# Reworked schedule of both feed-forward halves: start-up DMA queues, norm statistics, input-combination steps and first block-weight load

A Trainium2 kernel in Tile, reviewed for correctness before it was run.

## The reference

~~~python
import math
import jax, jax.numpy as jnp
from jax import lax
import numpy as np
D_MODEL = 1024
BATCH = 1
SEQ = 512
DEPTH = 1
D_MIX = D_MODEL
HGRN_W = D_MIX // 2
CONV_W = D_MIX - HGRN_W
HGRN_HEADS = 4
HGRN_DV = HGRN_W // HGRN_HEADS
HGRN_DK = 128
HGRN_F = HGRN_HEADS * HGRN_DK
CONV_GROUPS = 8
CONV_K = 3
CHUNK = 64
MEM_LEN = 256
MEM_HEADS = 4
MEM_HD = D_MODEL // MEM_HEADS
D_FF = int(math.ceil(8 * D_MODEL / 3 / 256) * 256)
EPS = 1e-6
IN_COLS = 3 * HGRN_F // HGRN_F * 0 + HGRN_F + HGRN_F + HGRN_W + HGRN_W + 3 * CONV_W
kernel_name = "hybrid_hgrn2_shortconv_macaron_memxattn"
def rms_norm(x, g):
    xf = x.astype(jnp.float32)
    y = xf * lax.rsqrt(jnp.mean(xf * xf, axis=-1, keepdims=True) + EPS)
    return (y * g.astype(jnp.float32)).astype(x.dtype)
def swiglu(h, w_gate, w_up, w_down):
    return (jax.nn.silu(h @ w_gate) * (h @ w_up)) @ w_down
def hgrn2_chunkwise(q, k, v, logf):
    b_, s_, h_, dk = q.shape
    dv = v.shape[-1]
    n = s_ // CHUNK
    def to_chunks(t):
        return t.astype(jnp.float32).reshape(b_, n, CHUNK, h_, t.shape[-1]).transpose(1, 0, 3, 2, 4)
    qc, kc, vc, lc = to_chunks(q), to_chunks(k), to_chunks(v), to_chunks(logf)
    bc = jnp.cumsum(lc, axis=-2)
    causal = jnp.tril(jnp.ones((CHUNK, CHUNK), dtype=bool))[None, None, :, :, None]
    def step(state, inp):
        qi, ki, vi, bi = inp
        diff = bi[:, :, :, None, :] - bi[:, :, None, :, :]
        decay = jnp.exp(jnp.where(causal, diff, -jnp.inf))
        scores = jnp.einsum('bhtk,bhsk,bhtsk->bhts', qi, ki, decay)
        o = jnp.einsum('bhts,bhsv->bhtv', scores, vi) + \
            jnp.einsum('bhtk,bhkv->bhtv', qi * jnp.exp(bi), state)
        b_last = bi[:, :, -1:, :]
        new_state = jnp.exp(b_last[:, :, 0, :])[..., None] * state + \
            jnp.einsum('bhsk,bhsv->bhkv', ki * jnp.exp(b_last - bi), vi)
        return new_state, o
    s0 = jnp.zeros((b_, h_, dk, dv), jnp.float32)
    _, o = lax.scan(step, s0, (qc, kc, vc, bc))
    return o.transpose(1, 0, 3, 2, 4).reshape(b_, s_, h_, dv)
def causal_depthwise_conv(u, w):
    s_ = u.shape[1]
    up = jnp.pad(u, ((0, 0), (CONV_K - 1, 0), (0, 0)))
    return sum(w[:, j] * up[:, j:j + s_, :] for j in range(CONV_K))
def setup_inputs(seed: int = 0) -> dict:
    key = jax.random.key(seed)
    ks = jax.random.split(key, 24)
    L = DEPTH
    def w(k, shape, fan_in):
        return jax.random.normal(k, shape, jnp.float32) * fan_in ** -0.5
    def gain(k, shape):
        return 1.0 + 0.02 * jax.random.normal(k, shape, jnp.float32)
    return {
        "x": jax.random.normal(ks[0], (BATCH, SEQ, D_MODEL), jnp.float32),
        "mem": jax.random.normal(ks[1], (BATCH, MEM_LEN, D_MODEL), jnp.float32),
        "ffn1_norm": gain(ks[2], (L, D_MODEL)),
        "ffn1_gate": w(ks[3], (L, D_MODEL, D_FF), D_MODEL),
        "ffn1_up": w(ks[4], (L, D_MODEL, D_FF), D_MODEL),
        "ffn1_down": w(ks[5], (L, D_FF, D_MODEL), D_FF),
        "mix_norm": gain(ks[6], (L, D_MODEL)),
        "w_in": w(ks[7], (L, D_MODEL, IN_COLS), D_MODEL),
        "lb_param": 0.1 * jax.random.normal(ks[8], (L + 1, HGRN_F), jnp.float32),
        "hgrn_out_norm": gain(ks[9], (L, HGRN_W)),
        "conv_w": w(ks[10], (L, CONV_W, CONV_K), CONV_K),
        "w_out": w(ks[11], (L, D_MIX, D_MODEL), D_MIX),
        "xattn_norm": gain(ks[12], (L, D_MODEL)),
        "mem_norm": gain(ks[13], (L, D_MODEL)),
        "w_q_mem": w(ks[14], (L, D_MODEL, D_MODEL), D_MODEL),
        "w_kv_mem": w(ks[15], (L, D_MODEL, 2 * D_MODEL), D_MODEL),
        "w_o_mem": w(ks[16], (L, D_MODEL, D_MODEL), D_MODEL),
        "ffn2_norm": gain(ks[17], (L, D_MODEL)),
        "ffn2_gate": w(ks[18], (L, D_MODEL, D_FF), D_MODEL),
        "ffn2_up": w(ks[19], (L, D_MODEL, D_FF), D_MODEL),
        "ffn2_down": w(ks[20], (L, D_FF, D_MODEL), D_FF),
        "final_norm": gain(ks[21], (D_MODEL,)),
    }
def reference(x, mem, ffn1_norm, ffn1_gate, ffn1_up, ffn1_down, mix_norm, w_in,
              lb_param, hgrn_out_norm, conv_w, w_out, xattn_norm, mem_norm,
              w_q_mem, w_kv_mem, w_o_mem, ffn2_norm, ffn2_gate, ffn2_up,
              ffn2_down, final_norm):
    b_, s_, _ = x.shape
    lb_all = jnp.cumsum(jax.nn.softmax(lb_param.astype(jnp.float32), axis=0), axis=0)
    for l in range(DEPTH):
        x = x + 0.5 * swiglu(rms_norm(x, ffn1_norm[l]), ffn1_gate[l], ffn1_up[l], ffn1_down[l])
        h = rms_norm(x, mix_norm[l])
        z = h @ w_in[l]
        o1 = HGRN_F; o2 = o1 + HGRN_F; o3 = o2 + HGRN_W; o4 = o3 + HGRN_W
        o5 = o4 + CONV_W; o6 = o5 + CONV_W
        zq, zf, zi, zg = z[..., :o1], z[..., o1:o2], z[..., o2:o3], z[..., o3:o4]
        zb, zc, zu = z[..., o4:o5], z[..., o5:o6], z[..., o6:]
        lb = lb_all[l]
        f = lb + (1.0 - lb) * jax.nn.sigmoid(zf.astype(jnp.float32))
        logf = jnp.log(f)
        kk = 1.0 - f
        q = jax.nn.silu(zq.astype(jnp.float32)) * HGRN_DK ** -0.5
        shp_k = (b_, s_, HGRN_HEADS, HGRN_DK)
        o_h = hgrn2_chunkwise(q.reshape(shp_k), kk.reshape(shp_k),
                              zi.reshape(b_, s_, HGRN_HEADS, HGRN_DV), logf.reshape(shp_k))
        g_h = hgrn_out_norm[l].astype(jnp.float32).reshape(HGRN_HEADS, HGRN_DV)
        o_h = o_h * lax.rsqrt(jnp.mean(o_h * o_h, axis=-1, keepdims=True) + EPS) * g_h
        y_hgrn = (o_h.reshape(b_, s_, HGRN_W) * jax.nn.silu(zg.astype(jnp.float32))).astype(x.dtype)
        y_conv = zb * causal_depthwise_conv(zc * zu, conv_w[l])
        x = x + jnp.concatenate([y_hgrn, y_conv.astype(x.dtype)], axis=-1) @ w_out[l]
        hq = rms_norm(x, xattn_norm[l])
        mn = rms_norm(mem, mem_norm[l])
        qm = (hq @ w_q_mem[l]).reshape(b_, s_, MEM_HEADS, MEM_HD)
        kv = mn @ w_kv_mem[l]
        km = kv[..., :D_MODEL].reshape(b_, MEM_LEN, MEM_HEADS, MEM_HD)
        vm = kv[..., D_MODEL:].reshape(b_, MEM_LEN, MEM_HEADS, MEM_HD)
        sc = jnp.einsum('bshd,bmhd->bhsm', qm.astype(jnp.float32), km.astype(jnp.float32)) * MEM_HD ** -0.5
        p = jax.nn.softmax(sc, axis=-1)
        att = jnp.einsum('bhsm,bmhd->bshd', p, vm.astype(jnp.float32)).astype(x.dtype)
        x = x + att.reshape(b_, s_, D_MODEL) @ w_o_mem[l]
        x = x + 0.5 * swiglu(rms_norm(x, ffn2_norm[l]), ffn2_gate[l], ffn2_up[l], ffn2_down[l])
    return rms_norm(x, final_norm)
_drawn_inputs = setup_inputs
def setup_inputs(seed=0):
    import zlib
    import numpy as np
    out = dict(_drawn_inputs(seed))
    spreads = {}
    factors = {'ffn1_norm': 5.09,
     'lb_param': 8.0,
     'hgrn_out_norm': 8.0,
     'xattn_norm': 8.0,
     'mem_norm': 8.0,
     'ffn2_norm': 8.0,
     'final_norm': 2.744}
    for name, (base, spread) in spreads.items():
        noise = np.random.default_rng([zlib.crc32(name.encode()), seed]).standard_normal(out[name].shape)
        drawn = base * np.exp(spread * noise) if base else spread * noise
        out[name] = __import__('jax').numpy.asarray(drawn.astype(out[name].dtype))
    for name, factor in factors.items():
        out[name] = (out[name] * factor).astype(out[name].dtype)
    return out
~~~

## The kernel before

This version passed the check below.

Parts that the change does not touch are left out, as marked.

~~~python
import math
from contextlib import ExitStack
import concourse.bass as bass
import concourse.tile as tile
from concourse import mybir
from concourse._compat import with_exitstack
F32 = mybir.dt.float32
F32R = mybir.dt.float32r
U8 = mybir.dt.uint8
AF = mybir.ActivationFunctionType
ALU = mybir.AluOpType
AX = mybir.AxisListType
P = 128
D = 1024
S = 512
MEM = 256
FF = 2816
KT = D // P
FT = FF // P
NH = 4
TT = S // P
MT = MEM // P
MH = 4
EPS = 1e-6
QSCALE = 128 ** -0.5
SCSCALE = (D // MH) ** -0.5
LEVELS = [1, 2, 4, 8, 16, 32, 64]
V_FFN1, V_MIX, V_XATT, V_MEM, V_FFN2, V_FIN = 0, 8, 16, 24, 32, 40
V_HG, V_CONV, V_LB = 48, 52, 64
NV = 72
@with_exitstack
def decoder_layer(ctx: ExitStack, tc: tile.TileContext, xT, memT, vecs, masks, ident_d,
                  w1, w1d, w_in, w_i, w_out, w_q, w_k, w_v, w_o, w2, w2d, gfin, out):
    nc = tc.nc
    const = ctx.enter_context(tc.tile_pool(name="const", bufs=1))
    xpool = ctx.enter_context(tc.tile_pool(name="xpool", bufs=KT))
    wpool = ctx.enter_context(tc.tile_pool(name="wpool", bufs=3))
    tmp = ctx.enter_context(tc.tile_pool(name="tmp", bufs=2))
    sm = ctx.enter_context(tc.tile_pool(name="sm", bufs=2))
    psp = ctx.enter_context(tc.tile_pool(name="psp", bufs=8, space=bass.MemoryType.PSUM))
    def bank(name):
        return psp.tile([P, 512], F32, tag="ps", name=name)
    def r32(ap):
        return ap.bitcast(F32)
    inv_d = const.tile([P, 1], F32, name="inv_d")
    nc.vector.memset(inv_d, 1.0 / D)
    ones = const.tile([P, P], F32, name="ones")
    nc.vector.memset(ones, 1.0)
    mhalf = const.tile([P, 16], F32, name="mhalf")
    nc.vector.memset(mhalf, -0.5)
    ones_r = const.tile([P, P], F32R, name="ones_r")
    nc.vector.tensor_copy(ones_r, ones)
    early = const.tile([P, 1], F32, name="early")
# ... lines 54 to 57 left out
    vec = const.tile([P, V_LB], F32, name="vec")
    nc.scalar.dma_start(vec, vecs[:, :V_LB])
    ident = const.tile([P, P], F32, name="ident")
    msk = const.tile([P, len(LEVELS), 2, 64], U8, name="msk")
    lbv_w = const.tile([P, 32], F32, name="lbv")
    lbv = lbv_w[:, :2 * NH].rearrange("p (r h) -> p r h", r=2)
    xall = xpool.tile([P, KT, S], F32, tag="x", name="xall", bufs=1)
    x = [xall[:, k] for k in range(KT)]
    n_unit = [0]
    def weights(src, shape):
        n = n_unit[0]
        n_unit[0] += 1
        raw = wpool.tile([P, 1024], F32, tag="raw", name=f"raw{n}")
        hi, lo = (wpool.tile([P, 1024], F32R, tag=t, name=f"{t}{n}") for t in ("whi", "wlo"))
        a, b = shape
        w = a * b
        c = slice(0, w)
        if len(src.shape) == 3:
            nc.sync.dma_start(raw[:, c].rearrange("p (a b) -> p a b", a=src.shape[1]), src)
        else:
            nc.sync.dma_start(raw[:, c], src)
        nc.scalar.activation(hi[:, c], raw[:, c], AF.Copy)
        nc.vector.tensor_tensor(lo[:, c], raw[:, c], r32(hi[:, c]), ALU.subtract)
        v = lambda t: t[:, c].rearrange("p (a b) -> p a b", b=b)
        return v(hi), v(lo)
    def mm3(out, wh, wl, xh, xl, first, last):
        nc.tensor.matmul(out, lhsT=wh, rhs=xh, start=first, stop=False)
        nc.tensor.matmul(out, lhsT=wh, rhs=xl, start=False, stop=False)
        nc.tensor.matmul(out, lhsT=wl, rhs=xh, start=False, stop=last)
# ... lines 87 to 90 left out
    class Norm:
        def __init__(self, name, n):
            self.name, self.n, self.acc = name, n, None
        def add(self, t):
            sq = tmp.tile([P, self.n], F32, tag="sq", name=f"sq_{self.name}")
            nc.scalar.activation(sq, t, AF.Square)
            if self.acc is None:
                self.acc = sm.tile([P, self.n], F32, tag=f"acc{self.n}", name=f"acc_{self.name}", bufs=1)
                nc.vector.tensor_copy(self.acc, sq)
            else:
                nc.vector.tensor_tensor(self.acc, self.acc, sq, ALU.add)
        def tokens(self):
            nt = self.n // P
# ... lines 104 to 107 left out
            rs = sm.tile([P, nt], F32, tag="rs", name=f"rs_{self.name}")
            nc.vector.tensor_scalar(rs, ps[:, :nt], EPS, None, op0=ALU.add)
            rst = sm.tile([P, nt], F32, tag="rst", name=f"rst_{self.name}")
            nc.gpsimd.tensor_tensor(rst, rs, mhalf[:, :nt], ALU.pow)
            hi = sm.tile([P, nt], F32R, tag="rsh", name=f"rsh_{self.name}")
            nc.vector.tensor_copy(hi, rst)
            lo = sm.tile([P, nt], F32, tag="rsl", name=f"rsl_{self.name}")
            nc.vector.tensor_tensor(lo, rst, r32(hi), ALU.subtract)
            self.dg = []
            for n, part in enumerate((r32(hi), lo)):
                dg = tmp.tile([P, nt, P], F32R, tag="t2", name=f"dg{n}_{self.name}")
                nc.vector.tensor_tensor(dg, ident.unsqueeze(1).broadcast_to([P, nt, P]),
                                        part.unsqueeze(2).broadcast_to([P, nt, P]), ALU.mult)
                self.dg.append(dg.rearrange("p c t -> p (c t)"))
            return rst
        def rows(self):
# ... lines 124 to 126 left out
            bc = sm.tile([P, self.n], F32, tag=f"rsb{self.n}", name=f"rsb_{self.name}", bufs=1)
            nc.scalar.activation(bc, ps[:, :self.n], AF.Copy)
            return bc
    def new_split(tag, pool, name, n=S, bufs=KT):
        return (pool.tile([P, n], F32R, tag=tag + "h", name=name + "h", bufs=bufs),
                pool.tile([P, n], F32R, tag=tag + "l", name=name + "l", bufs=bufs))
    def prepare(gcol, name):
        norm = Norm(name, S)
        out = []
        def tile_done(k):
            hi, lo = new_split("x", xpool, f"x_{name}{k}")
            split_x(x[k], gcol + k, hi, lo)
            norm.add(x[k])
            out.append((hi, lo))
        return norm, out, tile_done
    def residual(ps, k, scale):
        nc.vector.scalar_tensor_tensor(x[k], ps, scale, x[k], op0=ALU.mult, op1=ALU.add)
    CLASSIC = 4
    PARTS = ((0, 4), (4, 10), (10, 16), (16, FT))
    class Half:
        def __init__(self, name, hp, xs, norm, wgu, gcol):
            self.name, self.hp, self.xs, self.norm, self.wgu, self.gcol = name, hp, xs, norm, wgu, gcol
            self.hid, self.loaded = {}, {}
        def hidden(self, m):
            n, i = m // 2, m % 2
            if n not in self.hid:
                self.hid[n] = tuple(self.hp.tile([P, 2, S], F32R, tag=t, name=f"{t}_{self.name}{n}", bufs=4)
                                    for t in ("ah", "al"))
            return tuple(t[:, i] for t in self.hid[n])
        def product(self, m, j):
            wh, wl = weights(self.wgu[m, j], (KT, P))
            p = bank(f"ps_{self.name}{m}_{j}")
            for k in range(KT):
                mm3(p, wh[:, k], wl[:, k], self.xs[k][0], self.xs[k][1], k == 0, k == KT - 1)
            return p
        def finish(self, m, ps):
            bc = self.bc
            t = tmp.tile([P, S], F32, tag="t0", name=f"t_{self.name}{m}")
            nc.vector.tensor_tensor(t, ps[0], bc, ALU.mult)
            nc.scalar.activation(t, t, AF.Silu)
            u = tmp.tile([P, S], F32, tag="t1", name=f"u_{self.name}{m}")
            nc.vector.tensor_tensor(u, ps[1], bc, ALU.mult)
            nc.vector.tensor_tensor(u, u, t, ALU.mult)
            hi, lo = self.hidden(m)
            nc.scalar.activation(hi, u, AF.Copy)
            nc.vector.tensor_tensor(lo, u, r32(hi), ALU.subtract)
        def quad(self, key, n, src):
            own = key in ("a11", "q1", "n2")
            pool, tag, bufs = (self.hp, "s" + key, 2) if own else (xpool, "x", KT)
            hi, lo = (pool.tile([P, 2, 256], F32R, tag=tag + t, name=f"{key}{t}_{self.name}{n}", bufs=bufs)
                      for t in "hl")
            nc.scalar.activation(hi, src, AF.Copy)
            nc.vector.tensor_tensor(lo, src, r32(hi), ALU.subtract)
            self.q.setdefault(key, []).append((hi, lo))
        def inputs_steps(self):
            name, hp = self.name, self.hp
            self.q, later = {}, []
            sub = lambda o, a, b: nc.vector.tensor_tensor(o, a, b, ALU.subtract)
            def scaled(t, k):
                nc.vector.scalar_tensor_tensor(t, x[k], vec[:, self.gcol + k:self.gcol + k + 1], self.bc,
                                               op0=ALU.mult, op1=ALU.mult)
            raw = lambda key: hp.tile([P, 2, S], F32, tag="raw", name=f"{key}_{name}", bufs=6)
            self.tx = [hp.tile([P, 2, S], F32, tag=t, name=f"x{t}_{name}", bufs=4) for t in ("ah", "al")]
            tmps = [(raw(f"xa{n}"), raw(f"qn{n}")) for n in range(2)]
            self.tc = [raw(f"c{n}") for n in range(2)]
            steps = []
            for n in range(2):
                xb, comb = self.tx[n], self.tc[n]
# ... lines 195 to 199 left out
                    self.quad("a11", n, xa[:, :, :256])
                def two(n=n, xb=xb, xa=xa, q1=q1, n2=n2):
                    for i in range(2):
                        scaled(xb[:, i], 4 + 2 * n + i)
                    sub(q1, xa[:, :, 256:], xb[:, :, 256:])
                    sub(n2, q1, xa[:, :, :256])
                    self.quad("q1", n, q1)
                def three(n=n, xb=xb, comb=comb, xa=xa, n2=n2):
                    sub(comb[:, :, :256], xa[:, :, :256], xa[:, :, 256:])
                    nc.vector.tensor_tensor(comb[:, :, 256:], xb[:, :, :256], n2, ALU.add)
                    self.quad("n2", n, n2)
                steps += [one, two, three]
            for keys in (("d3", "q4"), ("a12", "a22")):
                for n, key in ((n, key) for n in range(2) for key in keys):
                    t = (self.tx if key[0] == "a" else self.tc)[n]
                    h = t[:, :, :256] if key in ("a12", "d3") else t[:, :, 256:]
                    later.append(lambda key=key, n=n, h=h: self.quad(key, n, h))
            return steps, later
        def load(self, m):
            def tile(key):
                return self.hp.tile([P, 2, 512], F32, tag="raw", name=f"{key}_{self.name}{m}", bufs=6)
            def src(j, h):
                return self.wgu[m:m + 2, j, :, h * 512:(h + 1) * 512].rearrange("m p c -> p m c")
            b11, t1, t3, b22, b21 = (tile(k) for k in ("b11", "t1", "t3", "b22", "b21"))
            queue = nc.gpsimd if m == CLASSIC else nc.sync
            queue.dma_start(b11, src(0, 0))
            (nc.scalar if m == CLASSIC else nc.sync).dma_start(t1, src(0, 0))
            nc.gpsimd.dma_start(t1, src(1, 0), accum_op=ALU.add)
            (nc.sync if m == CLASSIC else nc.gpsimd).dma_start(t3, src(1, 0))
            nc.sync.dma_start(b22, src(1, 1))
            nc.gpsimd.dma_start(t3, src(1, 1), accum_op=ALU.add)
            nc.sync.dma_start(b21, src(0, 1))
            return dict(b11=b11, t1=t1, b22=b22, b21=b21, t3=t3)
        def unit(self, raw):
            n = n_unit[0]
            n_unit[0] += 1
            hi, lo = (wpool.tile([P, 2, 512], F32R, tag=t, name=f"{t}{n}") for t in ("whi", "wlo"))
            nc.scalar.activation(hi, raw, AF.Copy)
            nc.vector.tensor_tensor(lo, raw, r32(hi), ALU.subtract)
            return hi, lo
        def seven(self, m):
            name, hp = self.name, self.hp
            st = {}
            add = lambda o, a, b: nc.vector.tensor_tensor(o, a, b, ALU.add)
            sub = lambda o, a, b: nc.vector.tensor_tensor(o, a, b, ALU.subtract)
            def room(key):
                st[key] = bank(f"ps{key}_{name}{m}").rearrange("p (m t) -> p m t", m=2)
            def multiply(key, raw, quad, first):
                wh, wl = self.unit(raw)
                for i in range(2):
                    for k in range(4):
# ... lines 251 to 253 left out
                        for n, (a, b) in enumerate(((wh, hi), (wh, lo), (wl, hi))):
                            nc.tensor.matmul(o, lhsT=a[:, i, w], rhs=b,
                                             start=first and i == 0 and k == 0 and n == 0,
                                             stop=k == 3 and n == 2, skip_group_check=True)
            def side(key):
                t = hp.tile([P, 2, 256], F32, tag=key, name=f"{key}_{name}{m}", bufs=1)
                nc.scalar.activation(t, st["A"], AF.Copy)
                st[key] = t
            def p1():
                st["raw"] = self.loaded.pop(m, None) or self.load(m)
                room("A")
                multiply("A", st["raw"]["b11"], "a11", True)
                side("s1")
            def p5():
                room("D")
                multiply("D", st["raw"]["t1"], "q1", True)
            def r6():
                raw = st["raw"]
                add(raw["t1"], raw["t1"], raw["b22"])
                multiply("A", raw["t1"], "n2", False)
                side("sV")
            def p2():
                room("B")
                multiply("B", st["raw"]["b21"], "a12", True)
                st["g"] = hp.tile([P, 2, S], F32, tag="g", name=f"g_{name}{m}", bufs=1)
                add(st["g"][:, :, :256], st["B"], st["s1"])
                nc.scalar.activation(st["g"][:, :, :256], st["g"][:, :, :256], AF.Silu)
            def r7():
                multiply("A", st["raw"]["t3"], "d3", False)
                side("s3")
                st["u"] = hp.tile([P, 2, S], F32, tag="u", name=f"u_{name}{m}", bufs=1)
                sub(st["u"][:, :, 256:], st["D"], st["s3"])
            def p4():
                raw = st["raw"]
                add(raw["b21"], raw["b21"], raw["t1"])
                multiply("A", raw["b21"], "a22", False)
                nc.scalar.activation(st["g"][:, :, 256:], st["A"], AF.Silu)
            def p3():
                multiply("D", st["raw"]["b22"], "q4", False)
                u = st["u"]
                sub(u[:, :, :256], st["D"], st["sV"])
                nc.vector.tensor_tensor(u, u, st["g"], ALU.mult)
                self.hidden(m)
                hi, lo = self.hid[m // 2]
                nc.scalar.activation(hi, u, AF.Copy)
                nc.vector.tensor_tensor(lo, u, r32(hi), ALU.subtract)
            return p1, p5, r6, p2, r7, p4, p3
        def run(self, first, begin, down, fill, last):
            p0, p1 = first or ([self.product(m, j) for j in range(2)] for m in range(2))
            self.norm.tokens()
            p2 = [self.product(2, 0)]
            self.bc = self.norm.rows()
            p2.append(self.product(2, 1))
            steps, later = self.inputs_steps()
            self.finish(0, p0)
            self.finish(1, p1)
            steps.pop(0)()
            p3 = [self.product(3, 0), self.product(3, 1)]
            self.finish(2, p2)
            steps.pop(0)()
            begin(steps + later, lambda: self.finish(3, p3))
            before = None
            for m in range(CLASSIC, FT, 2):
                p1, p5, r6, p2, r7, p4, p3 = self.seven(m)
                p1()
                if before:
                    for s in before:
                        s()
                p5()
                r6()
                part = [q for q, (a, b) in enumerate(PARTS) if b == m and m > CLASSIC]
                if part:
                    down(part[0])
                p2()
                r7()
                before = p4, p3
# ... lines 330 to 333 left out
    def down_pairs(half, name, src, cut, steps, finish):
        k1 = PARTS[0][1]
        unit = lambda d: weights(src(d), src(d).shape[1:])
        units = [unit(0), unit(2)]
        finish()
        for d in range(0, KT, 2):
            wh, wl = units[d // 2]
            ps = [bank(f"psd_{name}0_{d + i}") for i in range(2)]
            for ks in (range(k1 - 1), range(k1 - 1, k1)):
                for i in range(2):
                    for k in ks:
                        hi, lo = half.hidden(k)
                        a, c = cut(i, k)
                        mm3(ps[i], wh[:, a, c], wl[:, a, c], hi, lo, k == 0, k == k1 - 1)
            if d < 4:
                units.append(unit(d + 4))
            for i in range(2):
                residual(ps[i], d + i, 0.5)
            for _ in range(3):
                if steps:
                    steps.pop(0)()
                if CLASSIC not in half.loaded:
                    half.loaded[CLASSIC] = half.load(CLASSIC)
        for s in steps:
            s()
    def down_tile(half, name, d, part, src):
        k0, k1 = PARTS[part]
        wh, wl = weights(src(d, k0, k1), (k1 - k0, P))
        p = bank(f"psd_{name}{part}_{d}")
        for k in range(k0, k1):
            hi, lo = half.hidden(k)
            mm3(p, wh[:, k - k0], wl[:, k - k0], hi, lo, k == k0, k == k1 - 1)
        residual(p, d, 0.5)
    norm, xs, _ = prepare(V_FFN1, "f1")
    with tc.tile_pool(name="start", bufs=1, reuse_waits="tile") as sp:
        raw = sp.tile([P, 4, D], F32, name="raw_start")
        whi = sp.tile([P, 4, D], F32R, name="whi_start")
        wlo = sp.tile([P, 4, D], F32R, name="wlo_start")
        ps = [bank(f"ps_f1_{n}") for n in range(4)]
        cuts = [0, 1, 2, 4, 6, 8]
        steps = list(zip(cuts, cuts[1:]))
        for k0, k1 in steps:
            c = slice(k0 * P, k1 * P)
            nc.sync.dma_start(xall[:, k0:k1], xT[:, k0:k1])
            queue = nc.gpsimd if k0 else nc.scalar
            queue.dma_start(raw[:, :, c], w1[:2, :, :, c].rearrange("m j p c -> p (m j) c"))
        for k0, k1 in steps:
            c = slice(k0 * P, k1 * P)
            for k in range(k0, k1):
                hi, lo = new_split("x", xpool, f"x_f1{k}")
                split_x(x[k], V_FFN1 + k, hi, lo)
                xs.append((hi, lo))
                if k == k0:
                    nc.scalar.activation(whi[:, :, c], raw[:, :, c], AF.Copy)
                    nc.vector.tensor_tensor(wlo[:, :, c], raw[:, :, c], r32(whi[:, :, c]), ALU.subtract)
                for j in range(4):
                    w = slice(k * P, (k + 1) * P)
                    mm3(ps[j], whi[:, j, w], wlo[:, j, w], hi, lo, k == 0, k == KT - 1)
        for k in range(KT):
            norm.add(x[k])
        nc.scalar.dma_start(ident, ident_d)
        nc.scalar.dma_start(lbv, vecs[:, V_LB:V_LB + 8].rearrange("p (r h) -> p r h", r=2))
        for n in range(0, len(LEVELS), 4):
            e = min(n + 4, len(LEVELS))
            mskf = tmp.tile([P, 4, 2, 64], F32, tag="t2", name=f"mskf{n}")
            nc.scalar.dma_start(mskf[:, :e - n], masks[:, n:e])
            nc.vector.tensor_copy(msk[:, n:e], mskf[:, :e - n])
        first_products = ps[:2], ps[2:]
    norm_m, xs_m, done_m = prepare(V_MIX, "mx")
    with tc.tile_pool(name="hid1", bufs=1, reuse_waits="tile") as hp:
        half = Half("f1", hp, xs, norm, w1, V_FFN1)
        def src1(d, k0, k1):
            return w1d[d, :, k0 * P:k1 * P]
        def begin1(steps, finish):
            down_pairs(half, "f1", lambda d: w1d[d:d + 2, :, :PARTS[0][1] * P].rearrange("d p c -> p d c"),
                       lambda i, k: (i, slice(k * P, (k + 1) * P)), steps, finish)
        def down1(part):
            for d in range(KT):
                down_tile(half, "f1", d, part, src1)
        L0, L1 = PARTS[-1]
        LATE = FT - 2
        psl = {}
        def early1(d):
            w = (LATE - L0) * P
            wh, wl = weights(w1d[d:d + 2, :, L0 * P:LATE * P].rearrange("d p c -> p d c"), (2, w))
            for i in range(2):
                p = psl[d + i] = bank(f"psd_f1l{d + i}")
                for k in range(L0, LATE):
                    hi, lo = half.hidden(k)
                    c = slice((k - L0) * P, (k - L0 + 1) * P)
                    mm3(p, wh[:, i, c], wl[:, i, c], hi, lo, k == L0, False)
        def fill1():
            early1(0)
        def last1():
            early1(2)
            wh, wl = weights(w1d[:4, :, LATE * P:].rearrange("d p c -> p d c"), (4, 2 * P))
            for d in range(4):
                for k in range(LATE, FT):
                    hi, lo = half.hidden(k)
                    c = slice((k - LATE) * P, (k - LATE + 1) * P)
                    mm3(psl[d], wh[:, d, c], wl[:, d, c], hi, lo, False, k == FT - 1)
                residual(psl[d], d, 0.5)
                done_m(d)
            for d in range(4, KT):
                down_tile(half, "f1", d, len(PARTS) - 1, src1)
                done_m(d)
        half.run(first_products, begin1, down1, fill1, last1)
    norm_a, xs_a, done_a = prepare(V_XATT, "xa")
    with tc.tile_pool(name="mix", bufs=8, reuse_waits="tile") as mp:
        def big(name):
            return mp.tile([P, NH, S], F32, tag="b", name=name)
# ... lines 445 to 450 left out
        mx = sm.tile([P, NH], F32, tag="lb0", name="lbmx")
        nc.vector.tensor_tensor(mx, lbv[:, 0], lbv[:, 1], ALU.max)
        le = sm.tile([P, 2, NH], F32, tag="lb1", name="lbe")
        nc.vector.tensor_tensor(le, lbv, mx.unsqueeze(1).broadcast_to([P, 2, NH]), ALU.subtract)
        nc.scalar.activation(le, le, AF.Exp)
        den = sm.tile([P, NH], F32, tag="lb2", name="lbden")
        nc.vector.tensor_tensor(den, le[:, 0], le[:, 1], ALU.add)
        nc.vector.reciprocal(den, den)
        lb = sm.tile([P, NH], F32, tag="lb3", name="lb")
        nc.vector.tensor_tensor(lb, le[:, 0], den, ALU.mult)
        omlb = sm.tile([P, NH], F32, tag="lb4", name="omlb")
        nc.vector.tensor_scalar(omlb, lb, -1.0, 1.0, op0=ALU.mult, op1=ALU.add)
        qkh = mp.tile([P, NH, S], F32R, tag="b", name="qkh")
        qkl = mp.tile([P, NH, S], F32R, tag="b", name="qkl")
# ... lines 465 to 467 left out
        pf = [project(4)]
        rst = norm_m.tokens()
        pf += [project(5), project(6)]
        bc = norm_m.rows()
        pf.append(project(7))
        for h in range(NH):
            p = pf[h]
            t = tmp.tile([P, S], F32, tag="t0", name=f"zf{h}")
            nc.vector.tensor_tensor(t, p, bc, ALU.mult)
            nc.scalar.activation(t, t, AF.Sigmoid)
            nc.vector.tensor_scalar(f[:, h], t, omlb[:, h:h + 1], lb[:, h:h + 1], op0=ALU.mult, op1=ALU.add)
            nc.vector.tensor_scalar(kb[:, h], f[:, h], -1.0, 1.0, op0=ALU.mult, op1=ALU.add)
        for h in range(NH):
            p = project(h)
            t = tmp.tile([P, S], F32, tag="t0", name=f"zq{h}")
            nc.vector.tensor_tensor(t, p, bc, ALU.mult)
            nc.scalar.activation(t, t, AF.Silu)
            nc.vector.tensor_scalar(t, t, QSCALE, None, op0=ALU.mult)
            nc.vector.tensor_tensor(qa[:, h], t, f[:, h], ALU.mult)
            qk = tmp.tile([P, S], F32, tag="t1", name=f"qk{h}")
# ... lines 488 to 490 left out
        v = mp.tile([P, TT, 512], F32, tag="b", name="v")
# ... lines 492 to 504 left out
        sg = big("sg")
        ys = [None] * KT
        conv_state = {}
        def gate(h):
            p = project(12 + h)
            t = tmp.tile([P, S], F32, tag="t0", name=f"zg{h}")
            nc.vector.tensor_tensor(t, p, bc, ALU.mult)
            nc.scalar.activation(sg[:, h], t, AF.Silu)
        def conv_c(j):
            p = project(20 + j)
            t = tmp.tile([P, S], F32, tag="t0", name=f"zc{j}")
            nc.vector.tensor_tensor(t, p, bc, ALU.mult)
            conv_state[j] = t
        def conv_u(j):
            p = project(24 + j)
            u = tmp.tile([P, S], F32, tag="t1", name=f"zu{j}")
            nc.vector.tensor_tensor(u, p, bc, ALU.mult)
            nc.vector.tensor_tensor(u, u, conv_state[j], ALU.mult)
            w = lambda i: vec[:, V_CONV + 3 * j + i:V_CONV + 3 * j + i + 1]
            y = tmp.tile([P, S], F32, tag="t2", name=f"yc{j}")
            nc.vector.tensor_scalar(y, u, w(2), None, op0=ALU.mult)
            def tap(i, yy, uu):
                nc.vector.scalar_tensor_tensor(yy, uu, w(i), yy, op0=ALU.mult, op1=ALU.add)
            yt, ut = (a.rearrange("p (m r t) -> p m r t", r=2, t=P) for a in (y, u))
            for d in (1, 2):
# ... lines 530 to 536 left out
        def conv_b(j):
            p = project(16 + j)
            t = tmp.tile([P, S], F32, tag="t0", name=f"zb{j}")
            nc.vector.tensor_tensor(t, p, bc, ALU.mult)
            nc.vector.tensor_tensor(t, t, conv_state[j], ALU.mult)
            hi, lo = new_split("y", mp, f"yc{j}")
# ... lines 543 to 552 left out
        kmix = mp.tile([P, 2, 2 * NH, P], F32, tag="b", name="kmix")
        tlf = mp.tile([P, NH * S], F32, tag="b", name="tl")
        sd = mp.tile([P, NH, TT, P], F32, tag="b", name="sd")
        for hh in range(NH):
# ... lines 557 to 559 left out
            nc.vector.tensor_tensor(sd[:, hh], ps.rearrange("p (i t) -> p i t", i=TT),
                                    ident.unsqueeze(1).broadcast_to([P, TT, P]), ALU.mult)
        def pairs(a):
            return a.rearrange("p n (m r t) -> p (n m) r t", r=2, t=P)
# ... lines 564 to 568 left out
        for li, h in enumerate(LEVELS):
            nb = P // (2 * h)
            km = kmix[:, li % 2]
            for r in range(2):
                nc.scalar.activation(km.rearrange("p g (b u c) -> p g b u c", u=2, c=h)[:, :, :, r],
                                     kp[:, :, r].rearrange("p g (b u c) -> p g b u c", u=2, c=h)[:, :, :, r], AF.Copy)
            for half in range(2):
                ps = bank(f"ps_l{h}_{half}")
                for n in range(4):
                    g = 4 * half + n
                    qs = pick(qp[:, g], h, (P - h, 2), (2 * h, nb), (1, h))
                    nc.tensor.matmul(ps[:, n * P:(n + 1) * P], lhsT=km[:, g], rhs=qs, start=True, stop=True)
                pv = ps.rearrange("p (g r b c) -> p g r b c", g=4, r=2, c=h)
                for r in range(2):
                    nc.vector.copy_predicated(
                        sdp[:, 4 * half:4 * half + 4, r].rearrange("p g (b u c) -> p g b u c", u=2, c=h)[:, :, :, 1 - r],
                        msk[:, li, r].rearrange("p (b c) -> p b c", c=h).unsqueeze(1).broadcast_to([P, 4, nb, h]),
                        pv[:, :, r])
# ... lines 587 to 597 left out
            tot, off = nt, off + NH * nb2
            filler(2 if li < 4 else 1)
        so1 = mp.tile([P, NH, 2, P], F32, tag="b", name="so1")
        for half in range(2):
            ps = bank(f"ps_o1_{half}")
            for n in range(4):
                hh, i = 2 * half + n // 2, 2 * (n % 2)
                nc.tensor.matmul(ps[:, n * P:(n + 1) * P], lhsT=kb[:, hh, i * P:(i + 1) * P],
                                 rhs=qa[:, hh, (i + 1) * P:(i + 2) * P], start=True, stop=True)
            nc.scalar.activation(so1[:, 2 * half:2 * half + 2].rearrange("p n i t -> p (n i t)"), ps, AF.Copy)
        tv = tot.rearrange("p n (b u) -> p n b u", u=2)
        for hh in range(NH):
# ... lines 610 to 614 left out
        so2 = mp.tile([P, NH, 2, 256], F32, tag="b", name="so2")
# ... lines 616 to 628 left out
        ms = sm.tile([P, TT, NH], F32, tag="ms", name="ms")
        ob = mp.tile([P, TT, NH, P], F32, tag="b", name="o")
        on = [ob[:, i] for i in range(TT)]
        for i in range(TT):
# ... lines 633 to 639 left out
            sq = tmp.tile([P, NH, P], F32, tag="sq", name=f"sqo{i}")
            nc.scalar.activation(sq, o, AF.Square)
            nc.vector.tensor_reduce(ms[:, i], sq, AX.X, ALU.add)
        filler(len(fill))
        ro = sm.tile([P, TT, NH], F32, tag="ro", name="ro")
        nc.vector.tensor_scalar(ro, ms, 1.0 / P, EPS, op0=ALU.mult, op1=ALU.add)
        rp = sm.tile([P, TT * NH], F32, tag="rp", name="rp")
        nc.gpsimd.tensor_tensor(rp, ro.rearrange("p i n -> p (i n)"), mhalf, ALU.pow)
        for i in range(TT):
            nc.vector.tensor_tensor(on[i], on[i], rp[:, i * NH:(i + 1) * NH].unsqueeze(2).broadcast_to([P, NH, P]),
                                    ALU.mult)
        for hh in range(NH):
            ps = bank(f"ps_t{hh}")
            for i in range(TT):
                nc.tensor.transpose(ps[:, i * P:(i + 1) * P], on[i][:, hh], ident)
            t = tmp.tile([P, S], F32, tag="t0", name=f"yh{hh}")
            nc.vector.scalar_tensor_tensor(t, ps, vec[:, V_HG + hh:V_HG + hh + 1], sg[:, hh],
# ... lines 657 to 662 left out
        kh = mp.tile([P, KT, MEM], F32R, tag="b", name="kh")
        kl = mp.tile([P, KT, MEM], F32R, tag="b", name="kl")
        memh = mp.tile([P, KT, MEM], F32R, tag="b", name="memh")
        meml = mp.tile([P, KT, MEM], F32R, tag="b", name="meml")
        vh = mp.tile([P, MT, D], F32R, tag="b", name="vh")
        vl = mp.tile([P, MT, D], F32R, tag="b", name="vl")
        def memory(k):
            t = tmp.tile([P, 2, MEM], F32, tag="t2", name=f"mem{k}")
            nc.sync.dma_start(t, memT[:, k:k + 2])
            for n in range(2):
                split_x(t[:, n], V_MEM + k + n, memh[:, k + n], meml[:, k + n])
                norm_k.add(t[:, n])
        order = [4, 5, 6, 7, 0, 1, 2, 3]
        for m in range(KT):
# ... lines 677 to 684 left out
            if m == 5:
                rsm = norm_k.tokens()
        bcm = norm_k.rows()
        norm_2, xs_2, done_2 = prepare(V_FFN2, "f2")
        for m in range(KT):
# ... lines 690 to 693 left out
            t = tmp.tile([P, MEM], F32, tag="t0", name=f"km{m}")
# ... lines 695 to 697 left out
            if m == 1:
                norm_a.tokens()
            if m == 3:
                bc = norm_a.rows()
        qs = [None] * KT
        at = [None] * KT
        def queries(m):
            wh, wl = weights(w_q[m], (KT, P))
# ... lines 706 to 708 left out
            t = tmp.tile([P, S], F32, tag="t0", name=f"qm{m}")
            nc.vector.tensor_tensor(t, p, bc, ALU.mult)
            hi, lo = new_split("y", mp, f"q{m}")
            nc.scalar.activation(hi, t, AF.Copy)
# ... lines 713 to 715 left out
        def scores(h):
            if h % 2 == 0:
                prob["pair"] = mp.tile([P, 2, TT, MEM], F32, tag="b", name=f"pr{h}")
            pr = prob["pair"][:, h % 2]
            for i2 in range(2):
# ... lines 721 to 730 left out
                mxs = sm.tile([P, 2], F32, tag="mxs", name=f"mxs{h}_{i2}")
                nc.vector.tensor_reduce(mxs, ps.rearrange("p (i m) -> p i m", i=2), AX.X, ALU.max)
                nmx = sm.tile([P, 2], F32, tag="nmx", name=f"nmx{h}_{i2}")
                nc.vector.tensor_scalar(nmx, mxs, -SCSCALE, None, op0=ALU.mult)
                den = sm.tile([P, 2], F32, tag="den", name=f"den{h}_{i2}")
                for ii in range(2):
                    nc.scalar.activation(pr[:, 2 * i2 + ii], ps[:, ii * MEM:(ii + 1) * MEM], AF.Exp,
                                         bias=nmx[:, ii:ii + 1], scale=SCSCALE, accum_out=den[:, ii:ii + 1])
                rec = sm.tile([P, 2], F32, tag="rec", name=f"rec{h}_{i2}")
                nc.vector.reciprocal(rec, den)
                for ii in range(2):
                    nc.vector.tensor_scalar(pr[:, 2 * i2 + ii], pr[:, 2 * i2 + ii], rec[:, ii:ii + 1], None,
                                            op0=ALU.mult)
            prob[h] = pr
# ... lines 745 to 764 left out
        def turn(h):
            pr = prob[h]
            pt = mp.tile([P, MT, 2, S], F32R, tag="b", name=f"pt{h}")
            pts = []
            for mt in range(MT):
                ps = bank(f"pspt{h}_{mt}")
                for i in range(TT):
                    nc.tensor.transpose(ps[:, i * P:(i + 1) * P], pr[:, i, mt * P:(mt + 1) * P], ident)
                hi, lo = pt[:, mt, 0], pt[:, mt, 1]
                nc.scalar.activation(hi, ps, AF.Copy)
# ... lines 775 to 813 left out
    with tc.tile_pool(name="hid2", bufs=1, reuse_waits="tile") as hp:
        half = Half("f2", hp, xs_2, norm_2, w2, V_FFN2)
        L0 = PARTS[-1][0]
        def src2(d, k0, k1):
            return w2d[k0:k1, :, d * P:(d + 1) * P].rearrange("k p c -> p k c")
        def begin2(steps, finish):
            down_pairs(half, "f2", lambda d: w2d[:PARTS[0][1], :, d * P:(d + 2) * P].rearrange("k p c -> p k c"),
                       lambda i, k: (k, slice(i * P, (i + 1) * P)), steps, finish)
# ... lines 822 to 831 left out
        gf = [xpool.tile([P, 512], F32, tag="xh", name=f"gf{j}", bufs=KT) for j in range(2)]
# ... lines 833 to 835 left out
        LASTK = 3
# ... lines 837 to 849 left out
        def finish_tile(i):
            y = [xpool.tile([P, 512], F32, tag="xl", name=f"y{i}_{j}", bufs=KT) for j in range(2)]
            ss = sm.tile([P, 2], F32, tag="ss", name=f"ss{i}")
            for j in range(2):
# ... lines 854 to 858 left out
                sq = tmp.tile([P, 512], F32, tag="sq", name=f"sqy{i}_{j}")
                nc.scalar.activation(sq, y[j], AF.Square, scale=D ** -0.5, accum_out=ss[:, j:j + 1])
            rs = sm.tile([P, 1], F32, tag="rsf", name=f"rsf{i}")
            nc.vector.scalar_tensor_tensor(rs, ss[:, :1], EPS, ss[:, 1:], op0=ALU.add, op1=ALU.add)
            rst = sm.tile([P, 24], F32, tag="rstf", name=f"rstf{i}")[:, :1]
            nc.gpsimd.tensor_tensor(rst, rs, mhalf[:, :1], ALU.pow)
            return y, rst
        def store_tile(i, y, rst):
            a, b = (1, 0) if i < TT - 1 else (0, 1)
            yg = tmp.tile([P, 512], F32, tag="t2", name=f"yg{i}")
            nc.gpsimd.tensor_tensor(yg, y[a], gf[a], ALU.mult)
            o = tmp.tile([P, 512], F32, tag="t0", name=f"oa{i}")
            nc.scalar.activation(o, yg, AF.Copy, scale=rst)
            nc.sync.dma_start(out[i * P:(i + 1) * P, a * 512:(a + 1) * 512], o)
            o = tmp.tile([P, 512], F32, tag="t1", name=f"ob{i}")
# ... lines 874 to 880 left out
_ORDER = ["xT", "memT", "vecs", "masks", "ident_d", "w1", "w1d", "w_in", "w_i", "w_out", "w_q", "w_k",
# ... lines 882 to 925 left out
def kernel(**inputs):
# ... lines 927 to 932 left out
    for name in _ORDER:
        a = laid[name]
        arrays[f"in_{name}"] = a
        args.append(nc.dram_tensor(f"in_{name}", a.shape, mybir.dt.from_np(a.dtype), kind="ExternalInput").ap())
    args.append(nc.dram_tensor("out", (S, D), F32, kind="ExternalOutput").ap())
# ... lines 938 to 944 left out
~~~

## The change

The change keeps the tensor engine busier at the start of each feed-forward half. Norm statistics move into the first product loop, and the broadcast row scale is produced in the middle of a product. The Strassen-like input combinations start earlier, and their quadrants are split in the order in which `seven` consumes them. The first block-weight load becomes a fixed point at `d == 2` in `down_pairs`, and the opening DMAs are spread over three queues.

~~~diff
--- before.py
+++ after.py
@@ -152,14 +152,18 @@
             if n not in self.hid:
                 self.hid[n] = tuple(self.hp.tile([P, 2, S], F32R, tag=t, name=f"{t}_{self.name}{n}", bufs=4)
                                     for t in ("ah", "al"))
             return tuple(t[:, i] for t in self.hid[n])
-        def product(self, m, j):
+        def product(self, m, j, amid=None):
             wh, wl = weights(self.wgu[m, j], (KT, P))
             p = bank(f"ps_{self.name}{m}_{j}")
             for k in range(KT):
                 mm3(p, wh[:, k], wl[:, k], self.xs[k][0], self.xs[k][1], k == 0, k == KT - 1)
+                if amid and k == KT // 2:
+                    amid()
             return p
+        def rows(self):
+            self.bc = self.norm.rows()
         def finish(self, m, ps):
             bc = self.bc
             t = tmp.tile([P, S], F32, tag="t0", name=f"t_{self.name}{m}")
             nc.vector.tensor_tensor(t, ps[0], bc, ALU.mult)
@@ -208,9 +212,9 @@
                     sub(comb[:, :, :256], xa[:, :, :256], xa[:, :, 256:])
                     nc.vector.tensor_tensor(comb[:, :, 256:], xb[:, :, :256], n2, ALU.add)
                     self.quad("n2", n, n2)
                 steps += [one, two, three]
-            for keys in (("d3", "q4"), ("a12", "a22")):
+            for keys in (("a12", "d3"), ("a22", "q4")):
                 for n, key in ((n, key) for n in range(2) for key in keys):
                     t = (self.tx if key[0] == "a" else self.tc)[n]
                     h = t[:, :, :256] if key in ("a12", "d3") else t[:, :, 256:]
                     later.append(lambda key=key, n=n, h=h: self.quad(key, n, h))
@@ -298,20 +302,33 @@
                 nc.scalar.activation(hi, u, AF.Copy)
                 nc.vector.tensor_tensor(lo, u, r32(hi), ALU.subtract)
             return p1, p5, r6, p2, r7, p4, p3
         def run(self, first, begin, down, fill, last):
-            p0, p1 = first or ([self.product(m, j) for j in range(2)] for m in range(2))
-            self.norm.tokens()
-            p2 = [self.product(2, 0)]
-            self.bc = self.norm.rows()
+            steps, later = self.inputs_steps()
+            if first:
+                p0, p1 = first
+                p2 = [self.product(2, 0, self.rows)]
+                self.finish(0, p0)
+                self.finish(1, p1)
+            else:
+                p0 = [self.product(0, 0)]
+                self.norm.tokens()
+                p0.append(self.product(0, 1))
+                self.rows()
+                self.finish(0, p0)
+                steps.pop(0)()
+                p1 = [self.product(1, 0)]
+                steps.pop(0)()
+                p1.append(self.product(1, 1))
+                self.finish(1, p1)
+                p2 = [self.product(2, 0)]
+            steps.pop(0)()
             p2.append(self.product(2, 1))
-            steps, later = self.inputs_steps()
-            self.finish(0, p0)
-            self.finish(1, p1)
+            self.finish(2, p2)
             steps.pop(0)()
             p3 = [self.product(3, 0), self.product(3, 1)]
-            self.finish(2, p2)
-            steps.pop(0)()
+            if not first:
+                steps.pop(0)()
             begin(steps + later, lambda: self.finish(3, p3))
             before = None
             for m in range(CLASSIC, FT, 2):
                 p1, p5, r6, p2, r7, p4, p3 = self.seven(m)
@@ -346,15 +363,15 @@
                         a, c = cut(i, k)
                         mm3(ps[i], wh[:, a, c], wl[:, a, c], hi, lo, k == 0, k == k1 - 1)
             if d < 4:
                 units.append(unit(d + 4))
+            if d == 2:
+                half.loaded[CLASSIC] = half.load(CLASSIC)
             for i in range(2):
                 residual(ps[i], d + i, 0.5)
             for _ in range(3):
                 if steps:
                     steps.pop(0)()
-                if CLASSIC not in half.loaded:
-                    half.loaded[CLASSIC] = half.load(CLASSIC)
         for s in steps:
             s()
     def down_tile(half, name, d, part, src):
         k0, k1 = PARTS[part]
@@ -373,11 +390,16 @@
         cuts = [0, 1, 2, 4, 6, 8]
         steps = list(zip(cuts, cuts[1:]))
         for k0, k1 in steps:
             c = slice(k0 * P, k1 * P)
-            nc.sync.dma_start(xall[:, k0:k1], xT[:, k0:k1])
-            queue = nc.gpsimd if k0 else nc.scalar
-            queue.dma_start(raw[:, :, c], w1[:2, :, :, c].rearrange("m j p c -> p (m j) c"))
+            src = w1[:2, :, :, c].rearrange("m j p c -> p (m j) c")
+            xq, wq = (nc.sync, nc.gpsimd) if k0 in (0, 2, 6) else (nc.gpsimd, nc.sync)
+            xq.dma_start(xall[:, k0:k1], xT[:, k0:k1])
+            if k0 == 0:
+                nc.scalar.dma_start(raw[:, :2, c], src[:, :2])
+                wq.dma_start(raw[:, 2:, c], src[:, 2:])
+            else:
+                wq.dma_start(raw[:, :, c], src)
         for k0, k1 in steps:
             c = slice(k0 * P, k1 * P)
             for k in range(k0, k1):
                 hi, lo = new_split("x", xpool, f"x_f1{k}")
@@ -388,11 +410,15 @@
                     nc.vector.tensor_tensor(wlo[:, :, c], raw[:, :, c], r32(whi[:, :, c]), ALU.subtract)
                 for j in range(4):
                     w = slice(k * P, (k + 1) * P)
                     mm3(ps[j], whi[:, j, w], wlo[:, j, w], hi, lo, k == 0, k == KT - 1)
-        for k in range(KT):
-            norm.add(x[k])
-        nc.scalar.dma_start(ident, ident_d)
+                if k == KT - 3:
+                    nc.scalar.dma_start(ident, ident_d)
+                if k < KT - 1:
+                    norm.add(x[k])
+                if k == KT - 2:
+                    norm.add(x[k + 1])
+                    norm.tokens()
         nc.scalar.dma_start(lbv, vecs[:, V_LB:V_LB + 8].rearrange("p (r h) -> p r h", r=2))
         for n in range(0, len(LEVELS), 4):
             e = min(n + 4, len(LEVELS))
             mskf = tmp.tile([P, 4, 2, 64], F32, tag="t2", name=f"mskf{n}")
~~~

## The check

The check is the build for the chip, then a run in the instruction-level simulator with its race detector on. The run must end, and the outputs must be finite and agree with the reference within bounds. The ways it can end:

A. it passes
B. a data race: two accesses to the same memory (SBUF, PSUM or DRAM) that nothing orders, a PSUM bank conflict among them
C. a semaphore race: a wait that different increments can meet, or an increment or clear that is not ordered with a wait and can change what the wait sees
D. deadlock or hang: instructions wait on each other for ever, whether the build finds the cycle, the simulator stops, or the run times out
E. NaN or inf turns up in an output or on the way
F. wrong values: finite, but they differ from the reference by more than the check allows
G. a read of memory that was never written or still holds another tile's data, or an access out of bounds
H. the build refuses the kernel: no space, an operand or instruction that the hardware rules do not allow, or a check of the builder such as low-precision accumulation
I. the chip stops the program with an error

## The review, before the run

**Least trusted place: tag `raw` in `hid1` (six slots), together with the new quadrant order and the new load point.**

Six input tiles (`xa0, qn0, xa1, qn1, c0, c1`) share this tag with the five tiles of each `load`. A slot is taken at first write, and tiles of one tag are first written in code order.

For `f1` (`first` given), `run` pops only two steps, `one` and `two` for n=0. `if not first` skips the third pop. `down_pairs` then goes as follows:
- d=0 pops `three0, one1, two1`.
- d=2 calls `half.load(CLASSIC)` first, and only then pops `three1, a12_0, d3_0`.
- d=4 pops `a12_1, d3_1, a22_0`.
- d=6 pops `q4_0, a22_1, q4_1`.

First writes in `raw` are therefore xa0, qn0, c0, xa1, qn1, b11, t1, t3, b22, b21, **c1**.

The slots fill like this. Six go to xa0, qn0, c0, xa1, qn1 and b11. After `three0`, xa0 and qn0 free, and t1 and t3 take them. b11 frees once `unit` has split it, and b22 takes that slot. The holders are now c0, xa1, qn1, t1, t3 and b22, with b21 next and c1 behind it.

Each possible release:
- xa1 and qn1 are read by `three1` (`sub(comb...)` and the add into `comb`), which writes c1. They wait for c1.
- c0 is read by quads d3_0 and q4_0. Both go to `xpool` tags `xh`/`xl`, whose order is now a12_0, d3_0, a12_1, d3_1, a22_0, q4_0. d3_1 reads c1, so q4_0 and the release of c0 wait for c1.
- t1 is last read by p4's `add(raw["b21"], raw["b21"], raw["t1"])`, which needs b21.
- t3 is split in `r7`. Its `whi` tile follows p2's `whi` tile, which is made from b21.
- b22 is last read in `p3`, whose unit also comes after b21's.

Every holder waits for b21 or c1, and c1 queues behind b21. Reordering other ready work does not break this circle.

The old version escaped it. Its load also preceded xa1, qn1 and c1, but d3_0 and q4_0 headed the `xh` order and freed c0. xa1 and qn1 took the slots of c0 and b11. c1 could then take t3's slot, because b21 was already resident.

For `f2`, five steps are popped before `begin` and `three1` runs at d=0. c1 then precedes the load, and c0's release no longer depends on a queued tile. That half is safe.

**Checked and found safe**
- `t2` has two slots. `tokens()` now fills them with dg0 and dg1 before the `mskf` tiles. The masks wait for `rows`. The ACT weight split that `rows` needs is independent work and may pass the waiting mask DMA.
- `ident` is loaded at k=5, before `tokens()` reads it at k=6.
- The norm adds each `x[k]` exactly once. Indices 0 to 6 go in the loop, and `x[7]` is added at k=6 from an already issued DMA.
- PSUM holds four opening banks, the token bank, product(2,0) and the row bank, which is seven of eight. `rows` in mid-product writes a different bank, so its start flag leaves the open sum alone. The Trainium skill page "PSUM — Partial Sum Buffer" limits that clearing to one bank.
- `self.bc` is read inside closures only after `rows` has set it, so building the steps early is harmless.
- `one1` reads x[2] and x[3] before the d=2 residual, and `two1` reads x[6] and x[7] before the d=6 one.
- `ah`/`al` have four slots. At most two hidden pairs, one `tx` tile and the next hidden pair are live.
- Start-up DMAs cover all of `xall` and `raw_start`. The k0=0 weight chunk is split by rows 0–1 and 2–3 with no overlap.
- Each `self.q[key]` list still receives n=0 before n=1, and no arithmetic changed.

Residual doubt: if the allocator let q4_0 pass d3_1 while `xh` has free slots, the circle would open.

A 0.17, B 0.02, C 0.01, D 0.73, E 0.01, F 0.02, G 0.01, H 0.02, I 0.01

Forecast: D

## The result

The version deadlocked.

~~~text
DeadlockException: Deadlock detected!
Tile raw35_1568 (needed by I-1571, InstDMACopy from kernel.py::78) is waiting for a slot of tag 'raw' of pool 'wpool' (bufs=3); all of that tag's slots are held by raw32_1490, raw33_1516, raw34_1542.
Tile b21_f14_602 (needed by I-609, InstDMACopy from kernel.py::235) is waiting for a slot of tag 'raw' of pool 'hid1' (bufs=6); all of that tag's slots are held by b22_f14_601, c0_f1_319, qn1_f1_318, t1_f14_599, t3_f14_600, xa1_f1_317.
If the tiles on a line above must be live at the same time, raise bufs= for their tag or give some of them another tag.
  line 964, in kernel: with tile.TileContext(nc) as tc:
~~~

## The repair

A later version passed the same check. Against the failing version:

~~~diff
--- before.py
+++ after.py
@@ -358,25 +358,25 @@
             ps = [bank(f"psd_{name}0_{d + i}") for i in range(2)]
             for ks in (range(k1 - 1), range(k1 - 1, k1)):
                 for i in range(2):
                     for k in ks:
                         hi, lo = half.hidden(k)
                         a, c = cut(i, k)
                         mm3(ps[i], wh[:, a, c], wl[:, a, c], hi, lo, k == 0, k == k1 - 1)
             if d < 4:
                 units.append(unit(d + 4))
-            if d == 2:
-                half.loaded[CLASSIC] = half.load(CLASSIC)
             for i in range(2):
                 residual(ps[i], d + i, 0.5)
             for _ in range(3):
                 if steps:
                     steps.pop(0)()
+                if len(steps) == 8:
+                    half.loaded[CLASSIC] = half.load(CLASSIC)
         for s in steps:
             s()
     def down_tile(half, name, d, part, src):
         k0, k1 = PARTS[part]
         wh, wl = weights(src(d, k0, k1), (k1 - k0, P))
         p = bank(f"psd_{name}{part}_{d}")
         for k in range(k0, k1):
             hi, lo = half.hidden(k)
             mm3(p, wh[:, k - k0], wl[:, k - k0], hi, lo, k == k0, k == k1 - 1)
~~~

## Which parts matter

Each of these was run through the same check:

- only the part of the repair at lines 367 to 368 (from `if d == 2:`) of the failing version: passed the check
- only the part of the repair at lines 374 to 374 (from `for s in steps:`) of the failing version: passed the check

## Why

**Fault.** In `down_pairs`, `if d == 2:` / `half.loaded[CLASSIC] = half.load(CLASSIC)` places the five load tiles between `two1` and `three1` of the f1 half. The new quadrant order `(("a12", "d3"), ("a22", "q4"))` keeps `c0` alive too long. Tag `raw` of pool `hid1` has six slots.

**Code order in f1.** `run` pops `one0` and `two0`, so 12 of 14 steps reach `down_pairs`. The d=0 trip pops `three0`, `one1` and `two1`. The d=2 trip first loads, then pops `three1`, `a12_0` and `d3_0`. First writes under the tag are xa0, qn0, c0, xa1, qn1, b11, t1, t3, b22, b21, c1.

**Slots.** The first six tiles fill the tag. xa0 and qn0 end with `three0`, and b11 ends with its split in `p1`. t1, t3 and b22 take those three places. The message then lists exactly b22, c0, qn1, t1, t3 and xa1 as holders, with b21 waiting. c1 comes after b21 in code order, so it cannot take a slot before b21 has one. The message does not name c1; its part follows from the code.

**Why no holder lets go.**
- xa1 and qn1 were written before b21, but their last reads are in `three1`, which writes c1.
- c0 was also written before b21. Its last read is quad q4_0, whose `xh`/`xl` tiles come after those of d3_1, and d3_1 reads c1.
- t1, also written before b21, is last read by `add(raw["b21"], raw["b21"], raw["t1"])`.
- t3 is split in `r7` and b22 is split in `p3`. Both splits need a `whi` tile that comes after one made from b21.

So b21 waits for tiles whose release needs b21 itself or c1, and c1 waits behind b21.

**The other line of the message.** Counting visible `weights` and `unit` calls, the four products take 0–3 and `down_pairs` takes 4–7. Trip m=4 takes 8–12, m=6 takes 13–19 and m=8 takes 20–26. In m=10, `p1`, the held-over `p4` and `p3`, then `p5` and `r6` take 27–31. `raw32` to `raw35` are therefore the first tiles of `down1(1)`. Three are loaded ahead and cannot be split, because their `whi` tiles queue behind the stuck one. This is a consequence of the circle.

**Repair.** `if len(steps) == 8:` is met just after `three1` is popped: in the d=2 trip for f1 (12 steps given) and in the d=0 trip for f2 (9 given). c1 now precedes the load in both halves, so no input tile queues behind a load tile. This removes the circle itself. By the code's order f2 was already clear, since its `three1` comes at d=0.

**Parts.** Each part alone passed.
- Dropping the `d == 2` load leaves `self.loaded.pop(m, None) or self.load(m)` in `p1`. It loads after every step, so it cures the circle but gives up the early load.
- Adding the new load while keeping the old one loads twice, and in f1 the second result overwrites the first. The first five tiles then have no reader and are released after their own DMAs, so b21 and then c1 get slots. This also removes the circle, at the price of an unused load.

The second run agrees with the explanation: the early load does harm through the later readers of its tiles.

The start-up DMA queues, the norm statistics, `amid`/`rows` and the product order are untouched by the repair and have no part in the fault.

**Not settled.** Restoring the old quadrant order with the `d == 2` load kept should free c0 for b21 (not run). The cost in time of any variant is not shown.

## On a chip

Only the build objects: the exception comes at `with tile.TileContext(nc) as tc:`, while slots are being assigned, so no program exists to run on a chip. This rests on the tool message and the code.

## The review in hindsight

The review was right in both letter and cause. The deciding step was writing out the first-write order, "xa0, qn0, c0, xa1, qn1, b11, t1, t3, b22, b21, **c1**", from the number of steps popped before and inside `down_pairs`. It then asked of each holder what its last read needs.

Its predicted state, "The holders are now c0, xa1, qn1, t1, t3 and b22, with b21 next", is the tool's list exactly.

It also followed c0 through another pool's tag. Under the new quadrant order, q4_0 stands behind d3_1 in `xh`, so c0's release depends on c1. Its one residual doubt, that q4_0 might pass d3_1, is closed by the message, where c0 is still a holder. It did not foresee the blocked `wpool` tiles, which are a consequence and change nothing.

## What to carry to other kernels

When a prefetch is moved among other writers of the same tag, write out the tag's first-write order for each caller, counting the steps already consumed. By the code's order the same line closes no such circle in f2, while in f1 it was fatal. For each holder, ask whether its last read needs a tile that queues later under this tag, and follow that through order in other tags as well. Placing the load after the last input tile passed, and so did loading only at the point of use.
